# A change to a kernel

A Trainium2 kernel in raw Bass. Each change is traced through the code before it is run; then its result is given, and at the end why.

## The inputs

From the reference program:

~~~python
D_MODEL = 2048
BATCH = 1
SEQ = 256
DEPTH = 1
MIX_WIDTH = D_MODEL
DIFF_WIDTH = MIX_WIDTH // 2
MLA_WIDTH = MIX_WIDTH - DIFF_WIDTH
DH_DIFF = 64
DV_DIFF = 2 * DH_DIFF
H_DIFF = DIFF_WIDTH // DV_DIFF
QK_NOPE = 128
QK_ROPE = 64
QK_HEAD = QK_NOPE + QK_ROPE
V_MLA = 128
H_MLA = MLA_WIDTH // V_MLA
Q_LORA = 512
KV_LORA = 256
ROPE_THETA = 10000.0
D_FF = ((8 * D_MODEL + 3 * 256 - 1) // (3 * 256)) * 256
REL_BUCKETS = 32
REL_MAX_DIST = 128
Q_BLOCK = 128
EPS = 1e-6
Q_DIFF_COLS = H_DIFF * 2 * DH_DIFF
K_DIFF_COLS = H_DIFF * 2 * DH_DIFF
V_DIFF_COLS = H_DIFF * DV_DIFF
IN_COLS = Q_DIFF_COLS + K_DIFF_COLS + V_DIFF_COLS + Q_LORA + KV_LORA + QK_ROPE
CONV_WIDTH = D_MODEL // 2
CONV_K = 3
HEAD_DIM = 128
ATTN_WIDTH = D_MODEL // 2
N_HEADS = ATTN_WIDTH // HEAD_DIM
D_FF_2 = 4 * D_MODEL
BLOCK_Q = 128
SPLIT_SIZES = (CONV_WIDTH, CONV_WIDTH, CONV_WIDTH,
               ATTN_WIDTH, ATTN_WIDTH, ATTN_WIDTH,
               N_HEADS, D_MODEL, D_MODEL)
def setup_inputs(seed=0):
    out = dict(first_inputs(seed))
    for name, value in second_inputs(seed + 1).items():
        if name != "x":
            out[name + "_2"] = value
    return out
def setup_inputs(seed=0):
    import zlib
    import numpy as np
    out = dict(_drawn_inputs(seed))
    spreads = {}
    factors = {'g_norm1': 8.0,
     'g_q_diff': 8.0,
     'g_k_diff': 8.0,
     'lambda_vecs': 8.0,
     'g_subln': 8.0,
     'g_q_a': 8.0,
     'g_kv_a': 8.0,
     'g_q_mla': 8.0,
     'g_k_mla': 8.0,
     'g_norm2': 6.931,
     'g_mix_2': 3.077,
     'b_gate_2': 8.0,
     'g_mlp_2': 15.387,
     'g_final_2': 7.314,
     'b_f_2': 4.275}
    for name, (base, spread) in spreads.items():
        noise = np.random.default_rng([zlib.crc32(name.encode()), seed]).standard_normal(out[name].shape)
        drawn = base * np.exp(spread * noise) if base else spread * noise
        out[name] = __import__('jax').numpy.asarray(drawn.astype(out[name].dtype))
    for name, factor in factors.items():
        out[name] = (out[name] * factor).astype(out[name].dtype)
    return out
~~~

## The kernel

This version passes the check below. Parts that the changes do not touch are left out, as marked.

~~~python
import concourse.bass as bass
from concourse import mybir
from contextlib import ExitStack, contextmanager
import math
import numpy as np
F32 = mybir.dt.float32
F32R = mybir.dt.float32r
ACT = mybir.ActivationFunctionType
ALU = mybir.AluOpType
AX = mybir.AxisListType
P = 128
S = 256
TT = S // P
D = 2048
DC = D // P
NW = 512
UC = 2
DU = 2
RAW = 4
SPL = 4
AHEAD = 3
H = 8
# ... lines 23 to 27 left out
LAM0 = 0.8 - 0.6 * math.exp(0.0)
# ... lines 29 to 36 left out
ROWS1 = {}
ROWS2 = {}
# ... lines 39 to 45 left out
NROW1 = sum(k for _, k in ROWS1.values())
# ... lines 47 to 81 stand in the diff
        self.i = None
        self.per = {}
    def next(self, kind):
        self.n[kind] = self.n.get(kind, 0) + 1
        return self.value(kind, self.n[kind])
    def value(self, kind, n, times=1):
        if self.i is None or not self.per.get(kind, 0):
            return n
        return n + self.i * (times * self.per[kind])
# ... lines 91 to 94 left out
        before = dict(self.n)
        self.i, self.per = i, {"load": per.get("split", 0) // DU, **per}
# ... lines 97 to 102 left out
def build(nc, A, out, scr_bias, scr_x):
    ctx = ExitStack()
    with ctx:
        def sb(name, shape, dt=F32, c=ctx):
            return c.enter_context(nc.sbuf_tensor(name, shape, dt))
# ... lines 108 to 110 left out
        raw = sb("raw", [P, RAW, DU * UC * NW])
# ... lines 112 to 114 left out
            xT = sb("xT", [P, DC, S], F32, c1)
# ... lines 116 to 129 left out
        wide = sb("wide", [P, TT, D])
# ... lines 131 to 141 left out
        cols1 = sb("cols1", [P, P])
        cols2 = sb("cols2", [P, P])
        mcol = sb("mcol", [P, len(PARTS), DC])
        part = sb("part", [P, NW])
# ... lines 146 to 148 left out
        gsub = sb("gsub", [P, P])
# ... lines 150 to 163 left out
        rr = sb("rr", [P, 4])
# ... lines 165 to 170 stand in the diff
        lf = sb("lf", [P, 6, TT * H])
        cT = sb("cT", [H, S])
        relb = sb("relb", [32, H])
        lsc = sb("lsc", [P, 4])
        rows = tmp[:, 0, :].rearrange("p (a n) -> p a n", a=4)
        lvec = tmp[:, 1, 0:256]
        mirror = att[:, 0:P]
        lprod = tmp[:, 1, 256:384].rearrange("p (a d) -> p a d", a=2)
# ... lines 179 to 189 left out
        biasW = wide[:, :, :].rearrange("p t n -> p (t n)")[:, 0:H * 384]
        biasE = biasW.rearrange("p (h m) -> p h m", h=H)
        grow = v_tok[:, :, :].rearrange("p t n -> p (t n)")
        acc = [ctx.enter_context(nc.psum_tensor(f"acc{i}", [P, TT, NW], F32)) for i in range(3)]
        bank = [ctx.enter_context(nc.psum_tensor(f"bank{i}", [P, NW], F32)) for i in range(2)]
# ... lines 195 to 199 left out
        acc_free = [sem(f"acc_free{i}") for i in range(3)]
        bank_full = [sem(f"bank_full{i}") for i in range(2)]
        bank_free = [sem(f"bank_free{i}") for i in range(2)]
# ... lines 203 to 225 left out
        gain_in = sem("gain_in")
        x_in = sem("x_in")
        part_ready = sem("part_ready")
        mod_ready = sem("mod_ready")
        brow_ready = sem("brow_ready")
        brow_out = sem("brow_out")
        bias_in = sem("bias_in")
        rows2_in = sem("rows2_in")
        c_ready = sem("c_ready")
        col_ready = sem("col_ready")
        lam_in = sem("lam_in")
# ... lines 237 to 242 left out
        x_ready = sem("x_ready")
# ... lines 244 to 256 left out
        const_set = sem("const_set")
        lam_sum = sem("lam_sum")
        conv_ready = sem("conv_ready")
        h_scaled = sem("h_scaled")
        h_ready = sem("h_ready")
# ... lines 262 to 264 left out
        y_scaled = sem("y_scaled")
# ... lines 266 to 273 stand in the diff
                todo.append(("lat0",))
            if w == 9:
                todo.append(("lat0N",))
# ... lines 277 to 295 left out
        def heads_at(u, exp_lag=0):
            todo = []
            order = (("haE", 1), ("ha", 0)) if exp_lag else (("ha", 0), ("haE", 0))
            for s, lag in (("hT", 3), ("ho", 4), ("haW", 1 + exp_lag)) + order:
                if u >= lag and (u - lag) % 2 == 0 and (u - lag) // 2 < H:
                    todo.append((s, (u - lag) // 2))
            return todo
# ... lines 303 to 306 left out
        def _(sp):
            n = [0]
            def load(view, i=None, per=0, width=NW, kind="w"):
# ... lines 310 to 314 left out
                if before:
                    sem_, each = (part_ready, 1) if before[-1] == "a" else (lo_ready, DU)
                    m, step = each * before.count(before[-1]), each * ORDER[k:k + per].count(before[-1])
                    sp.wait_ge(sem_, m if i is None or not step else i * step + m)
                kc = view.shape[1]
                dst = raw[:, k % RAW, :].rearrange("p (k n) -> p k n", k=kc)[:, :, 0:width]
                sp.dma_start(dst, view).then_inc(raw_in[k % RAW], 16)
                n[0] += 1
                if kind == "w":
                    while ORDER[n[0]:n[0] + 1] == "a":
# ... lines 325 to 331 stand in the diff
                for r in range(row, row + rows_, 4 * P):
                    load(w[r:r + 4 * P, bass.ds(col, width)].rearrange("(k p) n -> p k n", p=P), i, per, width)
            def loop(count, per, body):
# ... lines 335 to 339 left out
            def pairs(w, row, rows_):
                per = rows_ // (4 * P) * 2
                def body(i):
                    for g in range(2):
                        group(w, row, rows_, i * (2 * NW) + g * NW, i=i, per=per)
                loop(D // (2 * NW), per, body)
            sp.dma_start(cst[:, :], A["consts"][:, 0:C_END]).then_inc(cst_in, 16)
# ... lines 347 to 358 stand in the diff
            for g in range(4):
                group(A["w_q_b"], 0, Q_LORA, g * 2 * QKH, width=2 * QKH)
# ... lines 361 to 416 left out
        def _(pe):
            L = Ledger()
            def wait_bank():
# ... lines 420 to 422 left out
                if before:
                    pe.wait_ge(bank_free[b], before if L.i is None else before + L.i * (L.per["bank"] // 2))
                return b, before + 1
            def taken(fill):
                pe.wait_ge(bank_free[fill[0]], fill[1])
            def unit(p, act, k0, first, last, width=NW, todo=()):
                u = L.n.get("unit", 0)
                if first:
                    m = L.n.get(("acc", p), 0)
                    L.next(("acc", p))
                    if m:
                        pe.wait_ge(acc_free[p], L.value(("acc", p), m))
                pe.wait_ge(lo_ready, L.next("unit"))
# ... lines 436 to 443 left out
                run(todo)
                modulate()
            def part_sums(a):
# ... lines 447 to 471 stand in the diff
                    if s[0] in stages:
# ... lines 473 to 479 stand in the diff
                b, m = wait_bank()
# ... lines 481 to 484 left out
            def normT(first=0, last=DC):
                if first == 0:
                    pe.wait_ge(diag_ready, L.next("diag"))
                for k in range(first, last, 2):
                    b, _ = wait_bank()
                    for c in range(2):
                        for t in range(TT):
                            ins = pe.matmul(bank[b][:, (2 * c + t) * P:(2 * c + t + 1) * P],
                                            x_res[:, t, (k + c) * P:(k + c + 1) * P], diag[:, t, :],
                                            start=True, stop=True)
                    ins.then_inc(bank_full[b], 1)
            def group(p, act, chunks, k0=0, width=NW, at=None, ready=None):
                for j in range(chunks // UC):
                    if ready:
                        ready(j)
                    unit(p, act, k0 + UC * j, j == 0, j == chunks // UC - 1, width)
                    if at and j in at:
                        at[j]()
            def normed_ready():
                base = L.n.get("tmp", 0)
                L.n["tmp"] = base + DC // 2
                return lambda j: pe.wait_ge(tmp_used, base + j + 1)
# ... lines 507 to 511 left out
            def cols_of(a, n):
                pe.wait_ge((rows_in, rows2_in)[a], 16 * len((ROWS1, ROWS2)[a]))
                b, _ = wait_bank()
                pe.transpose(bank[b][:, 0:n], rows[0:n, a, :], ident[0:n, 0:n]).then_inc(bank_full[b], 1)
            cols_of(0, NROW1)
            pe.wait_ge(hot_in, 48)
            b, _ = wait_bank()
# ... lines 519 to 543 stand in the diff
                for t in range(TT):
                    fills["qk", g, t] = turn(lambda j: stg[:, t * NW + j * P:t * NW + (j + 1) * P], 4)
# ... lines 546 to 558 left out
            def lgt_wait():
                m = L.n.get(("acc", 2), 0)
                L.next(("acc", 2))
                if m:
                    pe.wait_ge(acc_free[2], m)
# ... lines 564 to 607 left out
            stages.update({"qkT": qkT, "lat0T": lambda: latT(4), "lat1T": lambda: latT(2), "qbT": lambda g: qkvT("q", g),
# ... lines 609 to 618 stand in the diff
                unit(w // 8, ACTT, UC * (w % 8), w % 8 == 0, w % 8 == 7, NW if w < 8 else KV_LORA + ROPE,
                     window(24 + w))
# ... lines 621 to 624 left out
            for w in range(24, 28):
                if w == 24:
                    pe.wait_ge(tmp_used, L.n["tmp"])
                p, pair = w % 2, KV_PAIR[w - 24]
                m = L.n[("acc", pair)]
                L.next(("acc", pair))
                pe.wait_ge(acc_free[pair], m)
# ... lines 632 to 647 left out
            for u in range(16):
                if u < 4:
# ... lines 650 to 661 stand in the diff
                    turn(lambda j: stg[:, (j % 2) * NW + (k + j // 2) * P:(j % 2) * NW + (k + j // 2 + 1) * P], 4)
# ... lines 663 to 671 left out
            def split_taken():
                n0 = L.n["bank"] - 2
                def f():
                    for n_ in (n0, n0 + 1):
# ... lines 676 to 682 stand in the diff
            def ffn1(i):
                taken_ = split_taken()
                group(0, ACTT, DC)
# ... lines 686 to 695 left out
            ready = normed_ready()
# ... lines 697 to 805 left out
        def _(act):
            L = Ledger()
            def link(ins):
                ins.then_inc(ach, 1)
                act.wait_ge(ach, L.next("ach"))
# ... lines 811 to 822 left out
            def run(todo):
                for s in todo:
                    if s[0] in stages:
                        stages[s[0]](*s[1:])
            def unit(todo=()):
                split()
                L.next("unit")
                run(todo)
                skip_banks(banks_of(L.n["unit"] - 1))
            def units(n, at=None):
                for j in range(n):
                    unit()
                    if at and j in at:
                        at[j]()
            def sum_ready(ago=0):
                act.wait_ge(unit_used, L.value("unit", L.n["unit"] - ago))
            def next_bank():
                m = L.n.get("bank", 0)
                L.next("bank")
                b = m % 2
                act.wait_ge(bank_full[b], m // 2 + 1 if L.i is None else m // 2 + 1 + L.i * (L.per["bank"] // 2))
                return b
            def skip_banks(n):
                L.n["bank"] = L.n.get("bank", 0) + n
            def bank_to(dst, n=NW, shape=None):
                b = next_bank()
                src = bank[b][:, 0:n]
                if shape:
                    src = src.rearrange("p (k s) -> p k s", k=shape)
                act.activation(dst, src, ACT.Copy).then_inc(bank_free[b], 1)
# ... lines 853 to 892 left out
            def square(dst, src):
                act.activation(dst, src, ACT.Square).then_inc(sq_ready, 1)
# ... lines 895 to 899 left out
            for name, src in (("gqa", A["g_q_a"][0, :]), ("gkva", A["g_kv_a"][0, :]), ("sh1", b_ada("sh1")),
                              ("sc1", b_ada("sc1")), ("sh2", b_ada("sh2"))):
                at_, k = ROWS1[name]
                act.dma_start(rows[at_:at_ + k, 0, :], src.rearrange("(k p) -> k p", p=P)).then_inc(rows_in, 16)
            act.dma_start(x_res[:, :, :], A["x"][0, :, :].rearrange("(t p) n -> p t n", p=P)).then_inc(x_in, 16)
            act.wait_ge(col_ready, 1)
            act.wait_ge(const_set, 3)
# ... lines 907 to 936 stand in the diff
                square(sq, acc[1 - g // 2][:, :, :].rearrange("p t n -> p (t n)"))
            def qk_out(g):
                dst = (qT, kT)[g // 2]
                for t in range(TT):
                    bank_to(dst[:, 4 * (g % 2):4 * (g % 2) + 4, t * P:(t + 1) * P], shape=4)
            def v_out(g, p):
                sum_ready()
                act.activation(v_tok[:, :, (g % 2) * NW:(g % 2 + 1) * NW], acc[p][:, :, :], ACT.Copy) \
                    .then_inc(acc_free[p], 1)
            def v2_out(g, p):
# ... lines 947 to 950 left out
                ins.then_inc(acc_free[p], 1)
# ... lines 952 to 1005 left out
            stages.update({"qk": qk_sums, "qkT": qk_out, "v": lambda g: v_out(g, {4: 2, 5: 1}[g]),
                      "lat0": lat0, "lat0T": lambda: [scaled(k, cols1[:, ROWS1["gqa"][0]:]) for k in range(2)],
                      "lat1": lat1, "lat1T": lambda: scaled(0, cols1[:, ROWS1["gkva"][0]:]),
                      "qb": qb, "qbT": lambda g: qkvT(q_nope, q_rope, g), "kvb": kvb,
                      "kvbT": lambda g: qkvT(k_nope, k_rope, g), "daE": daE, "db": pT, "dc": dc,
# ... lines 1011 to 1023 stand in the diff
                          2: lambda: run(heads_at(18))}
                else:
# ... lines 1026 to 1033 stand in the diff
                if not first:
                    act.wait_ge(stg_ready, L.value("stg", L.n["stg"]))
                act.activation(sq, acc[0][:, :, :].rearrange("p t n -> p (t n)"), ACT.Silu).then_inc(act_ready, 1)
            def hidden_hi():
# ... lines 1038 to 1044 stand in the diff
                units(24, {7: silu_gate})
# ... lines 1046 to 1170 left out
        def _(pool):
            made = {"r": 0, "c": 0}
            def link(ins):
                made["c"] += 1
                ins.then_inc(pch, 1)
                pool.wait_ge(pch, made["c"])
            def inv_rms(width, n):
                r = made["r"] = made["r"] + 1
                pool.wait_ge(ss_ready, r)
                if r > 2:
                    pool.wait_ge(rstd_used, r - 2)
                slot = rstd[:, r % 2, 0:n]
                link(pool.tensor_scalar(slot, ss[:, 0:n], 1.0 / width, EPS, ALU.mult, ALU.add))
                pool.tensor_tensor(slot, slot, half[:, 0:n], ALU.pow).then_inc(rstd_ready, 1)
            pool.memset(half[:, :], -0.5).then_inc(const_set, 1)
            pool.memset(ones[:, :], 1.0).then_inc(const_set, 1)
            pool.memset(ccol[:, :, :], 0.0).then_inc(const_set, 1)
            pool.dma_start(mirror, A["consts"][:, C_END:C_END + P]).then_inc(hot_in, 16)
            pool.dma_start(relb[:, :], A["rel_bias"]).then_inc(hot_in, 16)
            pool.dma_start(hot, A["onehot"]).then_inc(hot_in, 16)
            pool.dma_start(lvec, A["lambda_vecs"][0, :, :].rearrange("a d -> (a d)").partition_broadcast(P)) \
                .then_inc(lam_in, 16)
            b_ada = lambda name: A["b_ada"][0, PARTS.index(name) * D:(PARTS.index(name) + 1) * D]
            for name, src in (("sc2", b_ada("sc2")), ("gt1", b_ada("gt1")), ("gt2", b_ada("gt2")),
                              ("gmix", A["g_mix_2"][0, :]), ("gmlp", A["g_mlp_2"][0, :]),
                              ("convw", A["conv_w_2"][0, :, :].rearrange("j n -> (j n)"))):
                at_, k = ROWS2[name]
                pool.dma_start(rows[at_:at_ + k, 1, :], src.rearrange("(k p) -> k p", p=P)).then_inc(rows2_in, 16)
            for dst, src in ((gq, A["g_q_diff"]), (gk, A["g_k_diff"]), (gsub, A["g_subln"]), (gqm, A["g_q_mla"]),
                             (gkm, A["g_k_mla"]), (bf, A["b_f_2"])):
                pool.dma_start(dst[:, :], src[0, :].partition_broadcast(P)).then_inc(gain_in, 16)
# ... lines 1202 to 1205 left out
            pool.dma_start(biasE, bass.AP(scr_bias.tensor, 0, [[1, P], [512, H], [1, 384]])).then_inc(bias_in, 16)
# ... lines 1207 to 1227 left out
        def _(dve):
            L = Ledger()
            def link(ins):
                ins.then_inc(dch, 1)
                dve.wait_ge(dch, L.next("dch"))
            def split():
# ... lines 1234 to 1236 left out
                ld = LOADS_W[u // DU]
# ... lines 1238 to 1241 left out
            def run(todo):
                for s in todo:
                    if s[0] in stages:
                        stages[s[0]](*s[1:])
            def unit(todo=()):
                split()
# ... lines 1248 to 1254 stand in the diff
                for c in range(4):
# ... lines 1256 to 1264 left out
                ins.then_inc(part_ready, 1)
# ... lines 1266 to 1272 stand in the diff
                ins.then_inc(part_ready, 1)
                dve.wait_ge(part_ready, L.value("groups", a + 1, 4))
# ... lines 1275 to 1296 stand in the diff
                    if at and j in at:
                        at[j]()
            def sum_ready():
                dve.wait_ge(unit_used, L.value("unit", L.n["unit"]))
            def free(p):
                dve.sem_inc(acc_free[p], 1)
            def next_bank():
                m = L.n.get("bank", 0)
                L.next("bank")
                b = m % 2
                dve.wait_ge(bank_full[b], m // 2 + 1 if L.i is None else m // 2 + 1 + L.i * (L.per["bank"] // 2))
                return b
# ... lines 1309 to 1311 left out
            def bank_lo_to(lo, hi, n=NW):
                b = next_bank()
                dve.wait_ge(bank_hi, L.next("bank_hi"))
                dve.tensor_tensor(lo, bank[b][:, 0:n], hi.bitcast(F32), ALU.subtract).then_inc(bank_free[b], 1)
# ... lines 1316 to 1323 left out
            def split_tmp_to(T, k):
                split_tmp(T[0][:, k:k + 2, :].rearrange("p k s -> p (k s)"),
                          T[1][:, k:k + 2, :].rearrange("p k s -> p (k s)"))
            def inv_rms():
                r = L.next("rstd")
                dve.wait_ge(rstd_ready, r)
                return rstd[:, r % 2, :]
            def inv_rms_used():
                dve.sem_inc(rstd_used, 1)
            ACTT, MIXT = (actT_hi, actT_lo), (mixT_hi, mixT_lo)
            def x_inv_rms():
                dve.wait_ge(xg_summed, L.n["xg"])
                dve.tensor_reduce(ss[:, 0:TT], ssx[:, :, :], AX.X, ALU.add).then_inc(ss_ready, 1)
                return inv_rms()
# ... lines 1338 to 1340 left out
            def diagonal(r):
                for t in range(TT):
                    ins = dve.tensor_scalar(diag[:, t, :], ident, r[:, t:t + 1], None, ALU.mult)
                link(ins)
                inv_rms_used()
                dve.sem_inc(diag_ready, 1)
            def norm():
                diagonal(x_inv_rms())
                for k in range(0, DC, 2):
                    split_tmp_to(ACTT, k)
# ... lines 1351 to 1353 left out
            def keep_inv_rms(dst, squared=None):
# ... lines 1355 to 1359 left out
                dve.sem_inc(r_kept, 1)
            def rope(x, c, s, dst, n, shaped):
                def halves(v):
                    if len(v.shape) == 3:
                        return v[:, :, 0:32], v[:, :, 32:64]
                    return v[:, :, :, 0:32], v[:, :, :, 32:64]
                (x1, x2), (o1, o2) = halves(x), halves(dst)
                a1, b2, a2, b1 = (shaped(rt[:, i, 0:n * 32]) for i in range(4))
# ... lines 1368 to 1372 left out
                return dve.tensor_tensor(o2, a2, b1, ALU.add)
            def loop(count, per, body):
# ... lines 1375 to 1380 stand in the diff
            dve.sem_inc(col_ready, 1)
            b = next_bank()
# ... lines 1383 to 1410 stand in the diff
                hi = actT_hi[:, 4 * q:4 * q + 4, :]
# ... lines 1412 to 1423 stand in the diff
            def qk(g):
# ... lines 1425 to 1427 left out
            def qkN(g):
# ... lines 1429 to 1480 left out
            def kvb(g):
                dve.wait_ge(sq_ready, L.next("sq"))
                link(dve.tensor_reduce(ss[:, 0:4], sq[:, 0:4 * P].rearrange("p (a d) -> p a d", d=P), AX.X, ALU.add))
                dve.tensor_tensor(ss[:, 0:4].rearrange("p (t h) -> p t h", t=TT),
                                  ss[:, 0:4].rearrange("p (t h) -> p t h", t=TT),
                                  sspe[:, :].unsqueeze(2).broadcast_to([P, TT, 2]), ALU.add).then_inc(ss_ready, 1)
            def kvbN(g):
# ... lines 1488 to 1499 left out
                dve.wait_ge(stg_ready, L.next("stg"))
# ... lines 1501 to 1507 stand in the diff
                pr = probs[:, :, :].rearrange("p (c t) s -> p c t s", c=2)
# ... lines 1509 to 1515 left out
                dve.tensor_reduce(nmx[:, 0:4], probs[:, :, :], AX.X, ALU.max, negate=True).then_inc(nmx_ready, 1)
# ... lines 1517 to 1555 left out
            stages.update({"qk": qk, "qkN": qkN, "qkT": lambda g: see_banks(2), "lat0N": lambda: lat(0, Q_LORA), "lat0T": lambda: latT(4), "lat1N": lat1,
                      "lat1T": lambda: latT(2), "qb": qb, "qbN": qbN, "qbT": lambda g: see_banks(2), "kvb": kvb,
                      "kvbN": kvbN, "kvbT": lambda g: see_banks(2), "da": da, "daW": daW,
                      "db": lambda h: see_banks(1), "dc": dc, "dcN": dcN,
# ... lines 1560 to 1581 stand in the diff
                    dve.wait_ge(xb_in, 16)
                sum_ready()
                cols = slice(g * NW, (g + 1) * NW)
# ... lines 1585 to 1587 left out
                for t in range(TT):
                    ins = dve.tensor_tensor(s3[:, t, :], s3[:, t, :], grow[:, cols], ALU.mult)
# ... lines 1590 to 1598 stand in the diff
                    .then_inc(stg_ready, 1)
                dve.wait_ge(stg_ready, L.next("stg"))
                free(1)
            def gate_taken():
# ... lines 1603 to 1608 left out
            def add_down(dst, g):
                sum_ready()
# ... lines 1611 to 1617 stand in the diff
                units(16, {8: gate_taken})
# ... lines 1619 to 1626 left out
            def add_gated(g, src):
                cols = slice(g * NW, (g + 1) * NW)
# ... lines 1629 to 1876 left out
~~~

## The check

Each version is built for the chip and then run in the instruction-level simulator with its race detector on. The run must end, and the outputs must be finite and agree with the reference within bounds. A version can fail by a data race, a semaphore race, a deadlock, NaN or inf, wrong values, a read of memory that it has not written, or a refusal by the build. The simulator fills memory that was never written with NaN and refuses most reads of bytes that still belong to an earlier tile.

## Change 1, to the kernel above

~~~diff
--- before.py
+++ after.py
@@ -47,35 +47,47 @@
 NROW2 = sum(k for _, k in ROWS2.values())
 KV_PAIR = (0, 1, 2, 1)
 C_ID, C_TRI, C_COS, C_SIN, C_MASK, C_END = 0, 128, 256, 320, 384, 512
-GAPS = [2, 2, 2] + [3, 3, 2] * 2 + [2] * 6 + [1] * 36 + [0] * 3
-ORDER = "a" * 10 + "".join("w" + "a" * g for g in GAPS)
-assert len(GAPS) == 54 and sum(GAPS) == 80 - 10
+GAPS = [1] * 48 + [0] * 6
+ORDER = "a" * 32 + "".join("w" + "a" * g for g in GAPS)
+assert len(GAPS) == 54 and sum(GAPS) == 80 - 32
 ORDER += "w" * 8 + ("w" + "wa" * 4 + "w" * 7) * 4 + "w" * 12 * 6 + "w" * 4
 ORDER += "w" * (24 + 24 + 16 + 32 + 16 + 16 * 8)
 LOADS_W = [k for k, c in enumerate(ORDER) if c == "w"]
 LOADS_A = [k for k, c in enumerate(ORDER) if c == "a"]
 assert len(LOADS_A) == 4 * NADA
 PARTS = ("sh1", "sc1", "gt1", "sh2", "sc2", "gt2")
-ADA = [4 * j + g for g in range(4) for j in (0, 1)] + [4 * j + g for g in range(4) for j in (3, 4)]
-ADA += [4 * j + g for j in (2, 5) for g in range(4)]
-GT2 = 5 * D // NW
-def on_pe(a):
-    return 32 <= a < 80 or (a < 32 and a % 2 == 0)
+PAIRS = [(0, 0), (1, 0), (0, 1), (1, 1), (3, 0), (4, 0), (3, 1), (4, 1), (2, 0), (2, 1)]
+WIDE = 8 * len(PAIRS)
+GT2 = PARTS.index("gt2")
+def completed(a):
+    if a < WIDE:
+        return [a // 8] if a % 8 == 7 else []
+    return [len(PAIRS) + (a - WIDE) // 4] if a % 4 == 3 else []
+def prologue():
+    steps = []
+    for a in range(32):
+        steps += [("part", a)] + [("columns", n) for n in completed(a)]
+        if a == 3:
+            steps.append(("diagonal",))
+        if 5 <= a < 13:
+            steps.append(("x", 2 * (a - 5)))
+        if a == 13:
+            steps.append(("rows",))
+        if 14 <= a < 20:
+            steps.append(("mirror", a - 14))
+        if a in (19, 21):
+            steps.append(("modulated", (a - 19) // 2))
+    return steps
 def modulation(u):
     def products(v):
         after = [0, 1] if v == 0 else [v // DU + 1]
         return [LOADS_A.index(k) for j in after if v % DU == 0 and 0 <= j < len(LOADS_W) - 1
                 for k in range(LOADS_W[j] + 1, LOADS_W[j + 1])]
-    last = [a for v in (u - 1, u - 2) if v >= 0 and (v < 22) == (v == u - 1) for a in products(v)[-1:] if a % 4 == 3]
-    events = [("row", a // 4) for a in products(u - 3) if a % 4 == 3 and ADA[a // 4] >= GT2] if u >= 3 else []
-    events += [("columns", a // 4) for a in last]
-    for a in products(u):
-        if a % 4 == 0 and a - 1 in products(u):
-            events.append(("columns", a // 4 - 1))
-        events.append(("part", a))
-    return events
+    events = [("row", n) for a in (products(u - 3) if u >= 3 else []) for n in completed(a) if n >= len(PAIRS)]
+    events += [("columns", n) for a in (products(u - 2) if u >= 2 else []) for n in completed(a)]
+    return events + [("part", a) for a in products(u)]
 def banks_of(u):
-    return len([1 for what, n_ in modulation(u) if what != "part" or on_pe(n_)])
+    return len([1 for what, n_ in modulation(u) if what != "part" or n_ < WIDE])
 class Ledger:
     def __init__(self):
         self.n = {}
@@ -165,6 +177,7 @@
         ccol = sb("ccol", [P, DC, 32])
         ceff = sb("ceff", [P, TT, H])
         ones = sb("ones", [P, P])
+        sel = sb("sel", [P, 2])
         f_raw = sb("f_raw", [P, DC, H])
         f_hi = sb("f_hi", [P, DC, H], F32R)
         f_lo = sb("f_lo", [P, DC, H], F32R)
@@ -266,8 +279,8 @@
         r_last = sem("r_last")
         y_out = sem("y_out")
         def window(v):
-            todo = {-5: [("qk", 0)], -3: [("qkN", 0), ("qk", 2)], -2: [("qkT", 0)], -1: [("qkN", 2), ("v", 4)],
-                    0: [("qkT", 2)], 7: [("qk", 1)], 9: [("qkN", 1)], 11: [("qkT", 1)], 15: [("qk", 3)],
+            todo = {-17: [("qk", 0)], -15: [("qkN", 0)], -13: [("qkT", 0)], -9: [("qk", 2)], -7: [("qkN", 2)],
+                    -5: [("qkT", 2)], -1: [("v", 4)], 7: [("qk", 1)], 9: [("qkN", 1)], 11: [("qkT", 1)], 15: [("qk", 3)],
                     17: [("qkN", 3)], 19: [("qkT", 3)], 23: [("v", 5)]}.get(v, [])
             w = v - 24
             if w == 7:
@@ -325,7 +338,13 @@
                         ada(i, per)
             def ada(i=None, per=0):
                 a = LOADS_A.index(n[0])
-                r, col = a % 4 * 4 * P, ADA[a // 4] * NW
+                if a < WIDE:
+                    kind, pair = PAIRS[a // 8]
+                    r, col = a % 8 * 2 * P, kind * D + pair * 2 * NW
+                    load(A["w_ada"][r:r + 2 * P, col:col + 2 * NW].rearrange("(k p) n -> p k n", p=P), i, per,
+                         width=2 * NW, kind="a")
+                    return
+                r, col = a % 4 * 4 * P, GT2 * D + (a - WIDE) // 4 * NW
                 load(A["w_ada"][r:r + 4 * P, bass.ds(col if i is None else i * NW + col, NW)]
                      .rearrange("(k p) n -> p k n", p=P), i, per, kind="a")
             def group(w, row, rows_, col, width=NW, i=None, per=0):
@@ -347,12 +366,9 @@
             for name, src in (("c", A["c"][0, :]), ("g1", A["g_norm1"][0, :]), ("g2", A["g_norm2"][0, :])):
                 at_, k = ROWS1[name]
                 sp.dma_start(rows[at_:at_ + k, 0, :], src.rearrange("(k p) -> k p", p=P)).then_inc(rows_in, 16)
-            for _ in range(10):
+            for _ in range(32):
                 ada()
-            for q in range(4):
-                for g in (0, 2, 4):
-                    group(A["w_in"], q * 4 * P, 4 * P, g * NW)
-            for g in (1, 3, 5):
+            for g in (0, 2, 4, 1, 3, 5):
                 group(A["w_in"], 0, D, g * NW)
             group(A["w_in"], 0, D, LAT)
             group(A["w_in"], 0, D, LAT + NW, width=KV_LORA + ROPE)
@@ -447,25 +463,35 @@
                 ld = LOADS_A[a]
                 pe.wait_ge(raw_in[ld % RAW], L.landed(ld))
                 b, _ = wait_bank()
-                for c in range(4):
-                    ins = pe.matmul(bank[b][32 * c:32 * c + 32, :], ccol[:, 4 * (a % 4) + c, :],
-                                    raw[:, ld % RAW, c * NW:(c + 1) * NW], start=True, stop=True)
+                for c in range(2):
+                    for h in range(2):
+                        at_ = 32 * (2 * c + h)
+                        ins = pe.matmul(bank[b][at_:at_ + 32, :], ccol[:, 2 * (a % 8) + c, :],
+                                        raw[:, ld % RAW, (2 * c + h) * NW:(2 * c + h + 1) * NW], start=True, stop=True)
                 ins.then_inc(bank_full[b], 1)
             def part_columns(n_):
-                pe.wait_ge(part_ready, L.value("groups", 4 * (n_ + 1), 4))
+                wide_ = n_ < len(PAIRS)
+                pe.wait_ge(part_ready, 8 * (n_ + 1) if wide_ else
+                           L.value("groups", WIDE + 4 * (n_ - len(PAIRS) + 1), 4))
                 b, _ = wait_bank()
                 for j in range(4):
-                    ins = pe.matmul(bank[b][:, j:j + 1], part[:, j * P:(j + 1) * P], ones[:, 0:1], start=True, stop=True)
+                    if wide_:
+                        ins = pe.matmul(bank[b][:, 2 * j:2 * j + 2], part[:, j * P:(j + 1) * P], sel[:, :], start=True,
+                                        stop=True)
+                    else:
+                        ins = pe.matmul(bank[b][:, j:j + 1], part[:, j * P:(j + 1) * P], ones[:, 0:1], start=True,
+                                        stop=True)
                 ins.then_inc(bank_full[b], 1)
-            def part_row(n_):
+            def part_row(n_, kind=GT2, g=0):
                 pe.wait_ge(mod_ready, L.value("groups", n_ + 1))
                 b, _ = wait_bank()
-                kind, g = ADA[n_] // 4, ADA[n_] % 4
                 for j in range(4):
                     col = mcol[:, kind, 4 * g + j:4 * g + j + 1]
                     ins = pe.matmul(bank[b][:, j * P:(j + 1) * P], col.broadcast_to([P, P]), ident, start=True,
                                     stop=True)
                 ins.then_inc(bank_full[b], 1)
+            def gt1_row(g):
+                part_row(PAIRS.index((PARTS.index("gt1"), g // 2)), PARTS.index("gt1"), g)
             stages = {}
             def run(todo):
                 for s in todo:
@@ -473,7 +499,7 @@
                         stages[s[0]](*s[1:])
             def modulate():
                 for what, n_ in modulation(L.n["unit"] - 1):
-                    if what != "part" or on_pe(n_):
+                    if what != "part" or n_ < WIDE:
                         {"part": part_sums, "columns": part_columns, "row": part_row}[what](n_)
             ACTT, MIXT = (actT_hi, actT_lo), (mixT_hi, mixT_lo)
             def turn(src_of, n):
@@ -519,25 +545,17 @@
             pe.matmul(bank[b][0:H, :], relb[:, :], hot, start=True, stop=True).then_inc(bank_full[b], 1)
             pe.wait_ge(c_ready, 1)
             pe.wait_ge(const_set, 3)
-            def parts(a0, a1):
-                for a in range(a0, a1):
-                    if on_pe(a):
-                        part_sums(a)
-            parts(0, 4)
-            part_columns(0)
             pe.wait_ge(x_in, 16)
-            normT(0, DC // 2)
-            parts(4, 6)
-            normT(DC // 2, DC)
-            parts(6, 8)
-            part_columns(1)
-            cols_of(1, NROW2)
-            pe.wait_ge(bias_in, 16)
-            for n_ in range(6):
+            def mirror_chunk(n_):
+                pe.wait_ge(bias_in, 16)
                 b, _ = wait_bank()
                 pe.matmul(bank[b][:, :], mirror, biasW[:, n_ * NW:(n_ + 1) * NW], start=True, stop=True) \
                     .then_inc(bank_full[b], 1)
-            parts(8, 10)
+            todo_of = {"part": part_sums, "columns": part_columns, "x": lambda k: normT(k, k + 2),
+                       "rows": lambda: cols_of(1, NROW2), "mirror": mirror_chunk}
+            for s in prologue():
+                if s[0] in todo_of:
+                    todo_of[s[0]](*s[1:])
             fills = {}
             def qkT(g):
                 pe.wait_ge(stg_ready, L.next("stg"))
@@ -609,10 +627,9 @@
                            "kvbT": lambda g: qkvT("k", g), "da": da, "db": attwT, "dc": dc, "dd": dd,
                            "ha": ha, "hT": attwT, "ho": lambda h: ho(h, v_mla)})
             for u in range(24):
-                q, p, j = u // 6, (1, 0, 2)[u % 6 // 2], u % 2
-                if u % 6 == 0:
-                    pe.wait_ge(h_ready, q + 1)
-                unit(p, ACTT, 4 * q + UC * j, q == 0 and j == 0, q == 3 and j == 1, todo=window(u - 24))
+                if u < 8 and u % 2 == 0:
+                    pe.wait_ge(h_ready, u // 2 + 1)
+                unit((1, 0, 2)[u // 8], ACTT, UC * (u % 8), u % 8 == 0, u % 8 == 7, todo=window(u - 24))
             for v in range(24):
                 unit(1 - (v // 8) % 2, ACTT, UC * (v % 8), v % 8 == 0, v % 8 == 7, todo=window(v))
             for w in range(16):
@@ -650,12 +667,12 @@
                     outputs_taken(UC * u)
                 unit((u // 4) % 2, MIXT, UC * (u % 4), u % 4 == 0, u % 4 == 3, todo=window(52 + u) + heads_at(u))
             for g in range(4):
-                at = {1: lambda g=g: part_row(16 + g)}
+                at = {1: lambda g=g: gt1_row(g)}
                 if g == 0:
-                    at = {0: lambda: run(heads_at(16)), 1: lambda: [run(heads_at(17)), part_row(16)],
+                    at = {0: lambda: run(heads_at(16)), 1: lambda: [run(heads_at(17)), gt1_row(0)],
                           2: lambda: run(heads_at(18))}
                 group(g % 2, MIXT, 8, k0=8, at=at, ready=(lambda j: outputs_taken(H + UC * j)) if g == 0 else None)
-            normT()
+            normT(0, 4)
             ready = normed_ready()
             def turn_stage(i=None):
                 for k in range(0, 4, 2):
@@ -676,7 +693,7 @@
                         m = n_ // 2 + 1
                         pe.wait_ge(bank_free[n_ % 2], m if L.i is None else m + L.i * (L.per["bank"] // 2))
                 return f
-            group(0, ACTT, DC, ready=ready)
+            group(0, ACTT, DC, at={j: lambda j=j: normT(2 * j + 4, 2 * j + 6) for j in range(6)}, ready=ready)
             group(1, ACTT, DC)
             pe.wait_ge(stg_ready, L.next("stg"))
             turn_stage()
@@ -907,30 +924,25 @@
             act.activation(ccol[:, :, 0:1], cols1[:, 0:DC].unsqueeze(2), ACT.Silu).then_inc(c_ready, 1)
             act.wait_ge(x_in, 16)
             x_sums()
-            def skip_parts(a0, a1):
-                skip_banks(sum(on_pe(a) for a in range(a0, a1)))
-            skip_banks(2 + 1)
-            skip_parts(0, 4)
-            for k in range(0, DC, 2):
-                bank_to(xT[:, k:k + 2, :].rearrange("p k s -> p (k s)"))
-                if k == DC // 2 - 2:
-                    skip_parts(4, 6)
-            skip_parts(6, 8)
-            skip_banks(1 + 1)
             def modulated(q):
-                act.wait_ge(mod_ready, 2 * (q + 1))
+                act.wait_ge(mod_ready, 2 * (q // 2 + 1))
                 for k in range(4 * q, 4 * q + 4):
                     ins = act.activation(xT[:, k, :], xT[:, k, :], ACT.Identity, scale=mcol[:, 1, k:k + 1],
                                          bias=mcol[:, 0, k:k + 1])
                 ins.then_inc(h_scaled, 1)
-            modulated(0)
-            for n_ in range(6):
-                bank_to(biasW[:, n_ * NW:(n_ + 1) * NW])
-            skip_parts(8, 10)
+            skip_banks(2)
+            todo_of = {"part": lambda a: skip_banks(1), "columns": lambda n_: skip_banks(1), "rows": lambda: skip_banks(1),
+                       "x": lambda k: bank_to(xT[:, k:k + 2, :].rearrange("p k s -> p (k s)")),
+                       "mirror": lambda n_: bank_to(biasW[:, n_ * NW:(n_ + 1) * NW]), "modulated": modulated}
+            for s in prologue():
+                if s[0] in todo_of:
+                    todo_of[s[0]](*s[1:])
             act.wait_ge(lam_sum, 1)
             act.activation(lsc[:, 2:4], lsc[:, 0:2], ACT.Exp).then_inc(lam_exp, 1)
             for _ in range(AHEAD):
                 split()
+            modulated(2)
+            modulated(3)
             def qk_sums(g):
                 sum_ready()
                 before_sums()
@@ -1011,13 +1023,16 @@
                       "dd": lambda h: bank_hi_to(mixT_hi[:, h, :], S), "haE": haE, "hT": pT,
                       "ho": lambda h: bank_hi_to(mixT_hi[:, H + h, :], S)})
             for u in range(24):
-                if u in (4, 10, 16):
-                    modulated((u + 2) // 6)
                 unit(window(u - 24))
             for v in range(52):
                 unit(window(v))
             for u in range(16):
                 unit(window(52 + u) + heads_at(u))
+                if u % 4 == 3:
+                    p, n_ = (u // 4) % 2, u // 4
+                    sum_ready()
+                    act.activation(wide[:, :, n_ * NW:(n_ + 1) * NW], acc[p][:, :, :], ACT.Copy) \
+                        .then_inc(acc_free[p], 1)
             for g in range(4):
                 if g == 0:
                     at = {0: lambda: run(heads_at(16)), 1: lambda: [run(heads_at(17)), skip_banks(1)],
@@ -1026,8 +1041,8 @@
                     at = {0: lambda g=g: group_sums(g - 1), 1: lambda: skip_banks(1)}
                 units(4, at)
             group_sums(3)
-            act.wait_ge(mod_ready, 16)
-            for k in range(DC // 2):
+            act.wait_ge(mod_ready, 8)
+            for k in range(2):
                 scaled(k, mcol[:, 4, :], mcol[:, 3, :])
             def silu_gate(first=False):
                 sum_ready()
@@ -1038,7 +1053,8 @@
                 for k in range(2):
                     bank_hi_to(mixT_hi[:, 2 * k:2 * k + 2, :].rearrange("p k s -> p (k s)"))
             L.n["stg"] = 4 + 2 + 4 + 4
-            units(16, {7: lambda: silu_gate(first=True)})
+            units(16, {**{j: lambda j=j: scaled(j + 2, mcol[:, 4, :], mcol[:, 3, :]) for j in range(6)},
+                       7: lambda: silu_gate(first=True)})
             L.next("stg")
             hidden_hi()
             def ffn1(i):
@@ -1248,7 +1264,7 @@
                 L.next("unit")
                 run(todo)
                 for what, n_ in modulation(L.n["unit"] - 1):
-                    {"part": part_sums if on_pe(n_) else part_products, "columns": part_columns, "row": part_row}[what](n_)
+                    {"part": part_sums if n_ < WIDE else part_products, "columns": part_columns, "row": part_row}[what](n_)
             def part_products(a):
                 ld = LOADS_A[a]
                 dve.wait_ge(raw_in[ld % RAW], L.landed(ld))
@@ -1266,7 +1282,7 @@
                 dve.wait_ge(part_ready, L.value("groups", a + 1, 4))
             def part_sums(a):
                 b = next_bank()
-                if a % 4 == 0:
+                if a % 8 == 0:
                     ins = dve.tensor_copy(part[:, :], bank[b][:, :])
                 else:
                     ins = dve.tensor_tensor(part[:, :], part[:, :], bank[b][:, :], ALU.add)
@@ -1275,22 +1291,33 @@
                 dve.sem_inc(bank_free[b], 1)
             def part_columns(n_):
                 b = next_bank()
-                name, g = PARTS[ADA[n_] // 4], ADA[n_] % 4
-                at_ = (lambda base: bass.ds(base + 4 * g, 4)) if L.i is None else \
-                    (lambda base: bass.ds(L.i * 4 + (base + 4 * g), 4))
-                cols, rows_ = (cols1, ROWS1) if name in ROWS1 else (cols2, ROWS2)
-                dst = mcol[:, ADA[n_] // 4, slice(0, 4) if name == "gt2" else at_(0)]
-                link(dve.tensor_tensor(dst, bank[b][:, 0:4], cols[:, at_(rows_[name][0])], ALU.add))
+                if n_ < len(PAIRS):
+                    kind, pair = PAIRS[n_]
+                    name = PARTS[kind]
+                    cols, rows_ = (cols1, ROWS1) if name in ROWS1 else (cols2, ROWS2)
+                    at_ = lambda base: slice(base + 8 * pair, base + 8 * pair + 8)
+                    dst = mcol[:, kind, at_(0)]
+                    halves = lambda x: x.rearrange("p (h j) -> p h j", h=2)
+                    link(dve.tensor_tensor(halves(dst), bank[b][:, 0:8].rearrange("p (j h) -> p h j", h=2),
+                                           halves(cols[:, at_(rows_[name][0])]), ALU.add))
+                    dve.sem_inc(bank_free[b], 1)
+                    if name in ("sc1", "sc2"):
+                        link(dve.scalar_tensor_tensor(out=dst, in0=dst, scalar=1.0,
+                                                      in1=cols1[:, at_(ROWS1["g" + name[2]][0])], op0=ALU.add,
+                                                      op1=ALU.mult))
+                else:
+                    at_ = ROWS2["gt2"][0] + 4 * (n_ - len(PAIRS))
+                    link(dve.tensor_tensor(mcol[:, GT2, 0:4], bank[b][:, 0:4],
+                                           cols2[:, at_:at_ + 4] if L.i is None else cols2[:, bass.ds(L.i * 4 + at_, 4)],
+                                           ALU.add))
+                    dve.sem_inc(bank_free[b], 1)
+                dve.sem_inc(mod_ready, 1)
+            def part_row(n_, g=0):
+                b = next_bank()
+                link(dve.tensor_copy(grow[:, bass.ds(g * NW if L.i is None else L.i * NW, NW)], bank[b][:, :]))
                 dve.sem_inc(bank_free[b], 1)
-                if name in ("sc1", "sc2"):
-                    link(dve.scalar_tensor_tensor(out=dst, in0=dst, scalar=1.0,
-                                                  in1=cols1[:, at_(ROWS1["g" + name[2]][0])], op0=ALU.add, op1=ALU.mult))
-                dve.sem_inc(mod_ready, 1)
-            def part_row(n_):
-                b = next_bank()
-                g = ADA[n_] % 4
-                link(dve.tensor_copy(grow[:, bass.ds(g * NW if L.i is None else L.i * NW + g * NW, NW)], bank[b][:, :]))
-                dve.sem_inc(bank_free[b], 1)
+            def gt1_row(g):
+                part_row(0, g)
             def units(n, at=None):
                 for j in range(n):
                     unit()
@@ -1375,6 +1402,10 @@
                 with dve.Fori(0, count) as i:
                     with L.turns(i, count, per):
                         body(i)
+            link(dve.memset(sel[:, :], 0.0))
+            for c in range(4):
+                ins = dve.memset(sel[32 * c:32 * c + 32, c % 2:c % 2 + 1], 1.0)
+            link(ins)
             b = next_bank()
             link(dve.tensor_copy(cols1[:, 0:NROW1], bank[b][:, 0:NROW1]))
             dve.sem_inc(bank_free[b], 1)
@@ -1383,28 +1414,16 @@
             dve.tensor_copy(brow, bank[b][0:H, :]).then_inc(brow_ready, 1)
             dve.wait_ge(brow_ready, 1)
             dve.sem_inc(bank_free[b], 1)
-            def parts(*a_):
-                for a in a_:
-                    (part_sums if on_pe(a) else part_products)(a)
-            dve.wait_ge(c_ready, 1)
-            parts(0, 1)
-            diagonal(inv_rms())
-            parts(2, 3)
-            part_columns(0)
-            L.n["bank"] += 4
-            parts(4, 5)
-            L.n["bank"] += 4
-            parts(6, 7)
-            part_columns(1)
-            b = next_bank()
-            link(dve.tensor_copy(cols2[:, 0:NROW2], bank[b][:, 0:NROW2]))
-            dve.sem_inc(bank_free[b], 1)
-            dve.wait_ge(lam_in, 16)
-            lv = lvec.rearrange("p (a b d) -> p a b d", a=2, b=2)
-            link(dve.tensor_tensor(lprod, lv[:, :, 0, :], lv[:, :, 1, :], ALU.mult))
-            dve.tensor_reduce(lsc[:, 0:2], lprod, AX.X, ALU.add).then_inc(lam_sum, 1)
-            dve.wait_ge(gain_in, 16 * 6)
-            link(dve.tensor_scalar(gsub[:, :], gsub[:, :], 1.0 - LAM0, None, ALU.mult))
+            def second_rows():
+                b = next_bank()
+                link(dve.tensor_copy(cols2[:, 0:NROW2], bank[b][:, 0:NROW2]))
+                dve.sem_inc(bank_free[b], 1)
+                dve.wait_ge(lam_in, 16)
+                lv = lvec.rearrange("p (a b d) -> p a b d", a=2, b=2)
+                link(dve.tensor_tensor(lprod, lv[:, :, 0, :], lv[:, :, 1, :], ALU.mult))
+                dve.tensor_reduce(lsc[:, 0:2], lprod, AX.X, ALU.add).then_inc(lam_sum, 1)
+                dve.wait_ge(gain_in, 16 * 6)
+                link(dve.tensor_scalar(gsub[:, :], gsub[:, :], 1.0 - LAM0, None, ALU.mult))
             def modulated(q):
                 dve.wait_ge(h_scaled, q + 1)
                 src = xT[:, 4 * q:4 * q + 4, :]
@@ -1412,12 +1431,20 @@
                 link(dve.tensor_copy(hi, src))
                 dve.tensor_tensor(actT_lo[:, 4 * q:4 * q + 4, :], src, hi.bitcast(F32), ALU.subtract) \
                     .then_inc(h_ready, 1)
-            modulated(0)
-            L.n["bank"] += 6
-            bias_fills = [(m % 2, m // 2 + 1) for m in (L.n["bank"] - 2, L.n["bank"] - 1)]
-            parts(8, 9)
+            bias_fills = []
+            def turned():
+                bias_fills.append((L.n["bank"] % 2, L.n["bank"] // 2 + 1))
+                L.n["bank"] += 1
+            todo_of = {"part": part_sums, "columns": part_columns, "diagonal": lambda: diagonal(inv_rms()),
+                       "x": lambda k: turned(), "rows": second_rows, "mirror": lambda n_: turned(),
+                       "modulated": modulated}
+            for s in prologue():
+                if s[0] in todo_of:
+                    todo_of[s[0]](*s[1:])
             for _ in range(AHEAD):
                 split()
+            modulated(2)
+            modulated(3)
             dve.wait_ge(lam_exp, 1)
             link(dve.tensor_tensor(lam[:, :], lsc[:, 2:3], lsc[:, 3:4], ALU.subtract))
             link(dve.tensor_scalar(lam[:, :], lam[:, :], LAM0, None, ALU.add))
@@ -1501,7 +1528,7 @@
                 inv_rms_used()
             def da(h):
                 if h == 0:
-                    for b, m in bias_fills:
+                    for b, m in bias_fills[-2:]:
                         dve.wait_ge(bank_free[b], m)
                 dve.wait_ge(lgt_full, L.next("lgt"))
                 lg = lgt.rearrange("p (c t) s -> p c t s", c=2)
@@ -1560,22 +1587,15 @@
                       "dd": lambda h: bank_lo_to(mixT_lo[:, h, :], mixT_hi[:, h, :], S),
                       "ha": ha, "haW": haW, "hT": lambda h: see_banks(1), "ho": ho})
             for u in range(24):
-                if u in (4, 10, 16):
-                    modulated((u + 2) // 6)
                 unit(window(u - 24))
             for v in range(52):
                 unit(window(v))
             for u in range(16):
                 unit(window(52 + u) + heads_at(u))
-                if u % 4 == 3:
-                    p, n_ = (u // 4) % 2, u // 4
-                    sum_ready()
-                    link(dve.tensor_copy(wide[:, :, n_ * NW:(n_ + 1) * NW], acc[p][:, :, :]))
-                    free(p)
             for g in range(4):
-                at = {1: lambda g=g: part_row(16 + g)}
+                at = {1: lambda g=g: gt1_row(g)}
                 if g == 0:
-                    at = {0: lambda: run(heads_at(16)), 1: lambda: [run(heads_at(17)), part_row(16)],
+                    at = {0: lambda: run(heads_at(16)), 1: lambda: [run(heads_at(17)), gt1_row(0)],
                           2: lambda: run(heads_at(18))}
                 units(4, at)
                 if g == 0:
@@ -1590,9 +1610,9 @@
                 link(ins)
                 link(dve.tensor_tensor(x_res[:, :, cols], x_res[:, :, cols], s3, ALU.add))
                 group_ready()
-            dve.sem_inc(x_ready, 1)
-            norm()
-            link(dve.memset(wide[:, :, :], 0.0))
+            diagonal(x_inv_rms())
+            for k in range(0, 4, 2):
+                split_tmp_to(ACTT, k)
             def hidden():
                 sum_ready()
                 dve.tensor_tensor(stg, sq, acc[1][:, :, :].rearrange("p t n -> p (t n)"), ALU.mult) \
@@ -1611,7 +1631,8 @@
                 link(dve.tensor_tensor(dst[:, :, g * NW:(g + 1) * NW], dst[:, :, g * NW:(g + 1) * NW],
                                        acc[g % 2][:, :, :], ALU.add))
                 free(g % 2)
-            units(16, {8: gate_taken})
+            units(16, {**{j: lambda j=j: split_tmp_to(ACTT, 2 * j + 4) for j in range(6)}, 8: gate_taken,
+                       9: lambda: link(dve.memset(wide[:, :, :], 0.0))})
             hidden()
             hidden_lo()
             def ffn1(i):
~~~

### Trace

1. The diff in order.
- `GAPS`/`ORDER`: 32 leading `a` loads, then one per `w` for 48 loads. `PAIRS`, `WIDE`=80, `completed`, `prologue`, `modulation` and `banks_of` are new or rewritten.
- `sel` [P,2] is new.
- `window`: qk(0), qkN(0), qkT(0) at -17, -15, -13; qk(2) and its followers at -9, -7, -5.
- SP: wide `ada` of [2P rows, 2·NW cols]; w_in groups loaded whole, in order 0,2,4,1,3,5.
- PE: `part_sums`, `part_columns`, `part_row`, `gt1_row`, prologue from the list, unit order, split `normT`.
- ACT: prologue, `modulated` waits, copies of acc into `wide`, `mod_ready` wait 16→8, `scaled` interleaved.
- DVE: `part_sums` modulo 8, `part_columns`, `sel` memsets, prologue, `bias_fills[-2:]`, copies to `wide` removed, `x_ready` increment and `norm()` removed, `wide` memset moved.

2. Load counts. 32+48 = 80 wide parts, and the later `("w" + "wa" * 4 + "w" * 7) * 4` gives 16, so 96 in all. The old ORDER had 80+16, so the assertion on `4 * NADA` still holds.

3. Wide load shape. `kc`=2, slot DU·UC·NW = 2048 floats, so n = 1024 and width = 1024 fits exactly. Rows `a % 8 * 2 * P` reach 1792+256 = 2048. Columns kind·2048 + pair·1024 stay in the kind's part. Wide `a` now ends at w index 47, while the old list went on to 50, so no wide `a` moves into an SP loop past the old extent.

4. Arithmetic of the wide product. Quadrant 2c+h holds k-chunk c, half h, against `ccol[:, 2*(a%8)+c]`. `sel` has ones for quadrants 0 and 2 in column 0, for 1 and 3 in column 1. The result at bank column 2j+h is model column 4h+j of the pair. DVE reads `"p (j h) -> p h j"` and writes halves `"p (h j)"`: index 4h+j. It agrees. The DVE has one PSUM input here, as the Trainium skill's PSUM page asks. Each `start=True` matmul accumulates nothing later, so cleared bits do not matter.

5. Is `sel` ready? The zero memset is linked, four memsets follow with starts 0,32,64,96, the last linked. PE reads `sel` only after `part_ready` ≥ 8, incremented later by DVE. Closed.

6. Can DVE overwrite `part` before PE's `part_columns` reads it? Prologue: `columns` stands right after part 8n+7. In the units, products at u=0 are a=32,33, and at even u a = 33+u/2. Part 39 is at u=12, its columns at u=14, where part 40 also falls. The list puts columns before parts; DVE's `part_columns` waits on `bank_full` of the PE matmul before part 40's copy. The last wide, a=79, is at u=92, columns at 94. For gt2, parts are at 124,126,128,130, columns at 132, row at 133, next part at 148. Closed.

7. Ring of raw, 4 slots. After the prologue positions are 32 w, 33 a, 34 w, 35 a, 36 w, 37 a, 38 w. `AHEAD`=3 units touches w0 and w1 (32, 34), and unit 0 splits u=3 (w1), then consumes a=32,33. Position 36 needs 32, split earlier. Unit 3 needs 38, behind 37, which needs 33, consumed in unit 0. No cycle.

8. Bank order in the prologue. PE makes two fills, then part, columns, x, rows, mirror. ACT skips 2 and handles each kind once; DVE takes two and uses `next_bank` or `turned`. All follow `prologue()`. `diag_ready` comes at a=3, used at a=5. Eight x steps give k=0..14; six mirrors are at a=14..19.

9. xT readback on ACT. `modulated(0)` at a=19 waits `mod_ready` ≥ 2, given by columns(1) at a=15. PE needed later bank fills by then, so every x copy ending at a=12 had freed its bank. sh1 and sc1 pair 0 cover k 0..7 for q=0,1; q=2,3 wait for 4. DVE increments after sc1's second linked operation. Closed.

10. `bias_fills[-2:]`. With parts between them, mirror 4 and 5 use the same bank. Is mirror 0, in the other bank, covered? Columns(1) reuses that bank, so PE waited for its release before later fills. Closed. Removal of DVE's `c_ready` wait: PE waits on it before the first part, and DVE reads ccol only from a=80, after many `bank_full` waits.

11. PE units. u=0,2,4,6 wait h_ready 1..4, and unit u reads chunks 2u and 2u+1, inside q = u//2. Accs are 1,0,2 for eight units each: qk(0) at u=7 on acc 1, qk(2) at u=15 on acc 0, v(4) at u=23 on acc 2. Earlier qk writes over memory that might share with xT: PE unit 6 waited h_ready 4, so `sum_ready` at unit 7 follows the last xT read. The spacing 7, 9, 11 equals that of the later g, and qk(0) still precedes qk(2) for the rstd count.

12. gt1. Indices 8 and 9 need mod_ready 9 and 10. Columns of a=71 come at u=78, of a=79 at u=94. `gt1_row(0)` and `gt1_row(1)` run after units 93 and 97. sh2 and sc2 (indices 4..7) are done at u=62, so the wait for 8 is exact. gt2 uses n=10 with mod_ready 11+i, part_ready 84+4i, column base 0 plus i·NW. Agreed.

13. ACT writes `wide`, formerly DVE. The write is at units 79, 83, 87, 91, `acc_free[p]` incremented on the copy. Does DVE's later group read see it? PE group g=0 waits acc_free[0] after n=2, g=1 waits acc_free[1] after n=3; DVE's `sum_ready` follows PE. All four copies are covered. Bias reads by DVE in `da` precede `nmx_ready`, consumed by ACT's exponentials well before. The count per acc stays one.

14. Tail. PE makes k=0,2 chunks, then after unit j chunk 2j+4, j=0..5, so k reaches 14. ACT `scaled(j+2)` and DVE `split_tmp_to(2j+4)` match. Unit 2 needs tmp_used base+3, given after unit 0. Units 108..123 have no modulation banks, so order agrees. The `wide` memset after unit 9 is linked and comes before `add_down`.

15. `dve.sem_inc(x_ready, 1)` is gone. Does a wait remain? The printed PE `normT` waits on `diag_ready` and, through `wait_bank`, on `bank_free`, and no printed line waits on `x_ready`; the rest is left out. The same holds for other literal waits on `mod_ready`, whose total falls from 24 to 14. Neither is decided by printed lines.

16. Weighing. No printed line gives a race, stall or wrong index. The riskiest new access is ACT's write of `wide`, closed by `.then_inc(acc_free[p], 1)` and PE's `acc_free` wait. The residual risk is a hang from an unseen `x_ready` wait. The forecast is a pass.

Verdict before the run: it passes the check (chance of passing: 77 in 100).

### Result

The version passed the check. It also gave the right result on a Trainium2 chip.

## Why change 1 passed

A near version failed with a data race:

~~~text
RaceCondition: Serialization hazard (Pool instruction with Q7 core 2 writing SBUF partitions 32-47 then Pool instruction with Q7 core 0 writing SBUF partitions 32-47): the earlier instruction is Pool instruction #6 and engine Pool is only synchronized with Pool instructions through #4 when the current instruction issues; two Q7 cores both reading, or both writing, the same 16 SBUF partitions at the same time can corrupt data and hang the Pool engine (seen on trn2 hardware). Make the Pool engine wait for the earlier instruction's completion before it issues the current one.
Earlier instruction:
[cut]
~~~

From that version to this one:

~~~diff
--- before.py
+++ after.py
@@ -1029,4 +1029,9 @@
             for u in range(16):
                 unit(window(52 + u) + heads_at(u))
+                if u % 4 == 3:
+                    p, n_ = (u // 4) % 2, u // 4
+                    sum_ready()
+                    act.activation(wide[:, :, n_ * NW:(n_ + 1) * NW], acc[p][:, :, :], ACT.Copy) \
+                        .then_inc(acc_free[p], 1)
             for g in range(4):
                 if g == 0:
@@ -1196,7 +1201,4 @@
             pool.memset(half[:, :], -0.5).then_inc(const_set, 1)
             pool.memset(ones[:, :], 1.0).then_inc(const_set, 1)
-            for c in range(4):
-                pool.memset(sel[32 * c:32 * c + 32, c % 2:c % 2 + 1], 1.0)
-                pool.memset(sel[32 * c:32 * c + 32, 1 - c % 2:2 - c % 2], 0.0)
             pool.memset(ccol[:, :, :], 0.0).then_inc(const_set, 1)
             pool.dma_start(mirror, A["consts"][:, C_END:C_END + P]).then_inc(hot_in, 16)
@@ -1401,4 +1403,8 @@
                     with L.turns(i, count, per):
                         body(i)
+            link(dve.memset(sel[:, :], 0.0))
+            for c in range(4):
+                ins = dve.memset(sel[32 * c:32 * c + 32, c % 2:c % 2 + 1], 1.0)
+            link(ins)
             b = next_bank()
             link(dve.tensor_copy(cols1[:, 0:NROW1], bank[b][:, 0:NROW1]))
~~~

The easiest place to break was the new constant `sel`, whose ones are built in 32-partition pieces starting at 0, 32, 64 and 96. Here DVE builds it: `link(dve.memset(sel[:, :], 0.0))` finishes before the four ones memsets. Those touch disjoint partitions, and `link(ins)` closes the last. PE reads `sel` only after `part_ready`, which DVE raises later.

The near version wrote those pieces from Pool, straight after `pool.memset(ones[:, :], 1.0)`, with no Pool wait between. Pool cores are counted from the operand's start partition, so a full-height memset has core 2 on partitions 32-47, while a `sel` piece starting at 32 has core 0 there. The message names exactly those cores and partitions, and states the deciding rule: Pool must wait for the earlier completion. The Trainium skill's GPSIMD page supports the base, that consecutive Pool instructions are no barrier between cores. The later instruction must start at partition 32, as only the `sel` pieces of `c = 1` do among the printed Pool memsets; the earlier is likely the `ones` memset, though the message is cut before it lists either instruction.

With those pieces gone, the Pool memsets of `half`, `ones` and `ccol` all start at partition 0, so each core keeps its own partitions. The skill's core hazard is a Pool one; DVE has no such split.

The trace in hindsight. The forecast was right. Step 5 decided the piece that the near run bears on: it traced the linked zero memset, the four starts 0, 32, 64, 96 and the `part_ready` wait. It did not ask what the same writes would do on Pool. Step 15 left open the unseen `x_ready` and `mod_ready` waits; step 11 treated the overlap of `xT` with later buffers as possible, since those lines are left out. The pass settles that none of these stalls or races in the simulator, and the right result on the chip agrees. Step 16 named the ACT write of `wide` as riskiest; its `acc_free` closure stands.

To carry over. When a change builds a constant in partition pieces, check which engine writes them: on Pool, cores are counted from each operand's start partition, so neighbouring instructions with different starts over the same partitions need a completion wait.
